# A change to a kernel

A Trainium2 kernel in Tile for eight cores. Each change is traced through the code before it is run; then its result is given, and at the end why.

## The inputs

From the reference program:

~~~python
D_MODEL = 2048
BATCH = 1
SEQ = 256
DEPTH = 1
CONV_DIM = D_MODEL
CONV_WIDTH = 3
GDN_K_HEADS = 16
GDN_V_HEADS = 32
GDN_K_DIM = D_MODEL // GDN_K_HEADS
GDN_V_DIM = D_MODEL // GDN_V_HEADS
GDN_QK_WIDTH = GDN_K_HEADS * GDN_K_DIM
GDN_V_WIDTH = GDN_V_HEADS * GDN_V_DIM
GDN_CONV_WIDTH = 4
GDN_CHUNK = 64
FOX_HEADS = 16
FOX_DIM = D_MODEL // FOX_HEADS
FOX_WIDTH = FOX_HEADS * FOX_DIM
Q_BLOCK = 128
D_FF = 4 * D_MODEL
LN_EPS = 1e-5
NORM_EPS = 1e-6
DEEPNORM_ALPHA = (2 * DEPTH) ** 0.25
DEEPNORM_BETA = (8 * DEPTH) ** -0.25
SPLIT_SIZES = (CONV_DIM, CONV_DIM, CONV_DIM,
               GDN_QK_WIDTH, GDN_QK_WIDTH, GDN_V_WIDTH, GDN_V_WIDTH,
               GDN_V_HEADS, GDN_V_HEADS,
               FOX_WIDTH, FOX_WIDTH, FOX_WIDTH, FOX_HEADS,
               D_MODEL, D_MODEL, D_MODEL)
IN_WIDTH = sum(SPLIT_SIZES)
kernel_name = 'hybrid_conv_gdn_fox_gated_merge_deepnorm_adaln'
~~~

The reference program's inputs, by name, type and shape, before any split over the cores:

~~~text
x: bfloat16 [1, 256, 2048]
c: bfloat16 [1, 2048]
w_ada: bfloat16 [1, 2048, 12288]
b_ada: bfloat16 [1, 12288]
w_in: bfloat16 [1, 2048, 26704]
conv_w: bfloat16 [1, 3, 2048]
gdn_conv_w: bfloat16 [1, 4, 6144]
gdn_a_log: bfloat16 [1, 32]
gdn_dt_bias: bfloat16 [1, 32]
gdn_norm_w: bfloat16 [1, 64]
fox_f_bias: bfloat16 [1, 16]
w_branch_a: bfloat16 [1, 2048, 2048]
w_branch_b: bfloat16 [1, 2048, 2048]
w_branch_c: bfloat16 [1, 2048, 2048]
w_o: bfloat16 [1, 2048, 2048]
ln1_g: bfloat16 [1, 2048]
ln1_b: bfloat16 [1, 2048]
w_ff1: bfloat16 [1, 2048, 8192]
w_ff2: bfloat16 [1, 8192, 2048]
ln2_g: bfloat16 [1, 2048]
ln2_b: bfloat16 [1, 2048]
~~~

## The kernel

This version passes the check below. Parts that the changes do not touch are left out, as marked.

~~~python
import itertools
import numpy as np
import ml_dtypes
from concourse import mybir, bass
BF = mybir.dt.bfloat16
FP = mybir.dt.float32
ACT = mybir.ActivationFunctionType
ALU = mybir.AluOpType
AX = mybir.AxisListType
G8 = [list(range(8))]
ALPHA = 2.0 ** 0.25
LEVELS = [2, 4, 8, 16, 32, 64]
SEC = dict(cb=0, cc=2048, ch=4096, gq=6144, gk=8192, gv=10240, gz=12288, gate=14336,
           fq=14400, fk=16448, fv=18496, ff=20544, ma=20560, mb=22608, mc=24656)
def input_shard_spec():
    s = ("core_a", "core_b", "hbm")
    return {
        "w_branch_a": (None, None, s), "w_branch_b": (None, None, s), "w_branch_c": (None, None, s),
        "w_o": (None, None, s), "w_ff1": (None, None, s), "w_ff2": (None, s, None),
        "conv_w": (None, None, s), "gdn_a_log": (None, s), "gdn_dt_bias": (None, s),
        "fox_f_bias": (None, s), "ln1_g": (None, s), "ln1_b": (None, s),
    }
def _consts():
    i = np.arange(128)
    r, c = i[:, None], i[None, :]
    low1 = ((r // 2 == c // 2) & (r % 2 == 1) & (c % 2 == 0)).astype(np.float32)
    b = [-low1, -low1.T]
    for n in LEVELS:
        m = ((r // (2 * n) == c // (2 * n)) & ((r // n) % 2 == 1) & ((c // n) % 2 == 0)).astype(np.float32)
        b.append(-m.T)
    b.append((r == c // 16) * 1.0)
    cb = np.stack(b, 1).astype(ml_dtypes.bfloat16)
    cf = ((r % 16 == c % 16) / 2048.0).astype(np.float32)
    return cb, cf
def kernel(tc, ins, outs):
    nc = tc.nc
    V, S, P, T = nc.vector, nc.scalar, nc.gpsimd, nc.tensor
    cbn, cfn = _consts()
    cb_d = nc.inline_tensor(cbn, name="cb_d")
    cf_d = nc.inline_tensor(cfn, name="cf_d")
    cs_d = nc.inline_tensor((np.arange(256)[None, :] - 112 == np.arange(128)[:, None] % 16).astype(ml_dtypes.bfloat16), name="cs_d")
    with tc.sbuf_pool(name="w", bufs=10) as wp, tc.sbuf_pool(name="k", bufs=1) as kp, tc.sbuf_pool(name="b", bufs=5) as bp, \
            tc.sbuf_pool(name="t", bufs=2) as tp, tc.psum_pool(name="mm", bufs=4) as mp, \
            tc.psum_pool(name="ms", bufs=3) as sp:
        xfull = bp.tile([128, 4256], BF, name="xfull", tag="big")[:, 0:4096].rearrange("p (n c) -> p n c", n=2)
        XQ = ((0, 4), (4, 8), (8, 12), (12, 16))
        def xload(eng, i):
            k0, k1 = XQ[i]
            eng.dma_start(out=xfull[:, :, k0 * 128:k1 * 128], in_=ins["x"][0, :, k0 * 128:k1 * 128].rearrange("(n p) c -> p n c", p=128))
        xload(S, 0)
        crow = kp.tile([16, 128], BF, name="crow")
        S.dma_start(out=crow[:], in_=ins["c"][0, :].rearrange("(k p) -> k p", p=128))
        cft = kp.tile([128, 5, 128], FP, name="cft")
        TRI = cft[:, 0, :]
        pid = nc.sync.partition_id()
        pida = nc.scalar.partition_id()
        gate = [None]
        def behind(ins):
            if gate[0] is not None:
                tc.add_manual_dep(ins.ins, gate[0].ins.name,
                                  mybir.DependencyInfo(mybir.DependencyClass.Sync, mybir.DependencyReason.DATA), reason="exchange first")
            return ins
        flight = []
        def wdma(out, src, depth=3):
            ins = behind(nc.sync.dma_start(out=out, in_=src))
            if len(flight) >= depth:
                tc.add_manual_dep(ins.ins, flight[-depth].ins.name,
                                  mybir.DependencyInfo(mybir.DependencyClass.Sync, mybir.DependencyReason.DATA), reason="bounded stream")
            flight.append(ins)
        def follow(ins):
            tc.add_manual_dep(ins.ins, flight[-2].ins.name,
                              mybir.DependencyInfo(mybir.DependencyClass.Sync, mybir.DependencyReason.DATA), reason="in the stream's order")
            return ins
        def wslot(src, name, gates=None, pieces=((0, 8), (8, 16)), depth=3):
            t = wp.tile([128, 16, 256], BF, name=name, tag="w")
            sr = src.rearrange("(kt p) c -> p kt c", p=128)
            for i, (k0, k1) in enumerate(pieces):
                if gates is not None:
                    gate[0] = gates[i]
                wdma(t[:, k0:k1, :], sr[:, k0:k1, :], depth)
            return t
        def mm_tile(name):
            return mp.tile([128, 512], FP, name=name, tag="mm")
        def big(name):
            return bp.tile([128, 4256], BF, name=name, tag="big")[:]
        def ms_tile(shape, dt, name):
            return sp.tile(shape, dt, name=name, tag="ms")
        def bc(ap, ax, shape):
            return ap.unsqueeze(ax).broadcast_to(shape)
        nstream = [0]
        def exchange(dst, src, hold=None, **pat):
            nstream[0] += 1
            st = f"x{nstream[0]}"
            if hold is not None:
                tc.hold_ready_signals(G8, hold, stream=st)
            with tc.collective(replica_groups=G8, shared_outs=[dst], sems=1, stream=st) as cc:
                inc = cc.remote_dma_broadcast_einops(dst, src, remote_sem=cc.sems[0], **pat)
                trig = cc.last_trigger.ins
                cc.wait_inc(cc.sems[0], inc, acquire=[dst])
            return trig
        def gather(dst, src, pat, hold=None, **kw):
            return exchange(dst, src, hold, repeat=pat, **kw)
        def alltoall(dst, src, pat, hold=None, **kw):
            return exchange(dst, src, hold, rearrange=pat, **kw)
        S.preload_act_table_set("natural_log_exp_and_others")
        w_ada = ins["w_ada"]
        def ada_src(s):
            return w_ada[0, :, bass.ds(pid * 256 + s * 2048, 256)]
        ada_t = [wp.tile([128, 16, 256], BF, name=f"ada{s}", tag="w") for s in range(2)]
        AQ = ((0, 6), (6, 11), (11, 14), (14, 16))
        for k0, k1 in AQ:
            for s in range(2):
                nc.sync.dma_start(out=ada_t[s][:, k0:k1, :], in_=ada_src(s)[k0 * 128:k1 * 128, :].rearrange("(kt p) c -> p kt c", p=128))
        w_in = ins["w_in"]
        for i in (1, 2, 3):
            xload(nc.sync, i)
        def sec_slot(nm, **kw):
            return wslot(w_in[0, :, bass.ds(pid * 256 + SEC[nm], 256)], "w_" + nm, **kw)
        wgt = kp.tile([128, 1536], BF, name="wgt", tag="MF")
        wgl = wgt[:, 0:160].rearrange("p (t c) -> p t c", t=2)
        vec = kp.tile([23, 256], BF, name="vec")
        gcst = kp.tile([128, 10], BF, name="gcst")
        normw = kp.tile([128, 64], BF, name="normw")
        S.dma_start(out=vec[0:6, :], in_=ins["b_ada"][0, :].rearrange("(s c) -> s c", s=6)[:, bass.ds(pida * 256, 256)])
        ones_b = kp.tile([128, 128], BF, name="ones_b")
        V.memset(ones_b[:], 1.0)
        onesf = kp.tile([128, 128], FP, name="onesf")
        V.memset(onesf[:], 1.0)
        ONESF = onesf[:]
        c128_b = kp.tile([128, 128], BF, name="c128_b")
        V.memset(c128_b[:], 128.0)
        kb = kp.tile([128, 4], FP, name="kb")
        for i, val in enumerate((1.0, 1e-6, 128e-6, 1e-5)):
            V.memset(kb[:, i:i + 1], val)
        epsr = kp.tile([128, 2], FP, name="epsr")
# ... lines 136 to 138 left out
        idt = kp.tile([128, 128], BF, name="idt")
        P.affine_select(out=idt[:], in_=ones_b[:], compare_op=ALU.is_equal, fill=0.0, base=0, pattern=[[-1, 128]], channel_multiplier=1)
        ident = idt[:]
        pidp = nc.gpsimd.partition_id()
        P.dma_start(out=vec[6:9, :], in_=ins["conv_w"][0, :, :])
        for s in range(3):
            P.dma_start(out=vec[9 + 4 * s:13 + 4 * s, :], in_=ins["gdn_conv_w"][0, :, bass.ds(pidp * 256 + s * 2048, 256)])
        for i, nm in enumerate(["ln1_g", "ln1_b"]):
            P.dma_start(out=vec[21 + i:22 + i, :], in_=ins[nm][:, :])
        wj = sp.tile([128, 512], FP, name="wj", tag="fx", bufs=1)
        def warm(n, src):
            for _ in range(n):
                T.matmul(wj[:, 0:src.free_size()], lhsT=ones_b[:], rhs=src, start=True, stop=True)
        def sigmoid(dst, src, p=128):
            S.activation(dst, src, ACT.Exp, scale=-1.0)
            S.activation(dst, dst, ACT.Ln, bias=ONE[0:p])
            S.activation(dst, dst, ACT.Exp, scale=-1.0)
        def rsqrt(dst, src, eps, scale=1.0):
            S.activation(dst, src, ACT.Ln, bias=eps, scale=scale)
            S.activation(dst, dst, ACT.Exp, scale=-0.5)
        cth = kp.tile([16, 128], FP, name="cth")
        sigmoid(cth[:], crow[:], 16)
        cact = kp.tile([16, 128], BF, name="cact")
        V.tensor_tensor(cact[:], cth[:], crow[:], op=ALU.mult)
        ps = ms_tile([128, 16], BF, "ct_ps")
        T.transpose(ps[:], cact[:], ident[0:16, 0:16])
        cT = kp.tile([128, 16], BF, name="cT")
        V.tensor_copy(cT[:], ps[:])
        cTf = kp.tile([128, 16], FP, name="cTf")
        V.tensor_copy(cTf[:], cT[:])
        xT = big("xT")[:, 0:4096].rearrange("p (k c) -> p k c", k=16)
        def xtrans(i):
            for k in range(XQ[i][0], XQ[i][1], 2):
                ps = (mm_tile if k % 4 else lambda nm: ms_tile([128, 512], FP, nm))("xt_ps")[:].bitcast(BF)[:, 0:512].rearrange("p (k c) -> p k c", k=2)
                for e in range(2):
                    for n in range(2):
                        T.transpose(ps[:, e, n * 128:(n + 1) * 128], xfull[:, n, (k + e) * 128:(k + e + 1) * 128], ident)
                (V.tensor_copy if k <= 4 else S.copy)(xT[:, k:k + 2, :], ps[:])
        vT = kp.tile([128, 2, 23], FP, name="vT")
        def col(t, i):
            return vT[:, t, i:i + 1]
        mloc = kp.tile([128, 4], FP, name="mloc")
        addc = kp.tile([1, 4], BF, name="addc")
        V.memset(addc[:], 0.0)
        V.memset(addc[:, 1:2], 1.0)
        V.memset(addc[:, 3:4], 1.0)
        aps = mm_tile("ada_ps")
        with tc.manual_schedule(engines={mybir.EngineType.PE}):
            T.matmul(aps[:, 0:4], lhsT=ones_b[0:1, :], rhs=addc[:], start=True, stop=False)
            xtrans(0)
# ... lines 189 to 210 left out
        mall = kp.tile([128, 8, 4], FP, name="mall")
        utr = gather(mall[:], mloc[:], "R p x -> S p R x")
        for kt in range(16):
            V.tensor_scalar(uT[:, kt, :], xT[:, kt, :], mall[:, kt // 2, 2 * (kt % 2) + 1:2 * (kt % 2) + 2], mall[:, kt // 2, 2 * (kt % 2):2 * (kt % 2) + 1],
                            op0=ALU.mult, op1=ALU.add)
        for c0, c1, nm in ((0, 4, "gdn_dt_bias"), (4, 6, "fox_f_bias"), (6, 10, "gdn_a_log")):
            behind(P.dma_start(out=gcst[:, c0:c1], in_=ins[nm][0, :].partition_broadcast(128)))
        xloc = kp.tile([128, 2, 256], FP, name="xloc")
        P.tensor_scalar(xloc[:], xT[:, bass.ds(pidp * 2, 2), :], ALPHA, None, op0=ALU.mult)
        yga = big("yga")[:, 0:4096].rearrange("p (R t c) -> p R t c", R=8, t=2)
        zgw = big("zgw").rearrange("p (k x) -> p k x", k=16)
        ygc, ygb = (big(nm)[:, 0:4096].rearrange("p (R t c) -> p R t c", R=8, t=2) for nm in ("ygc", "ygb"))
        KTS = list(range(16))
        def uk(kt):
            return uT[:, kt, :]
        cbt = kp.tile([128, 3 + len(LEVELS), 128], BF, name="cbt")
        tb2 = kp.tile([128, 2, 128], BF, name="tb2")
        def chan_mm(slot, t, rhs, name, n=256):
            ps = mm_tile(name)
            for kt in KTS:
                T.matmul(ps[:, 0:n], lhsT=slot[:, kt, t * 128:(t + 1) * 128], rhs=rhs(kt), start=kt == KTS[0], stop=kt == KTS[-1])
            return ps
        urhs = uk
        def gk_mm():
            pss = [mm_tile("gk") for _ in range(2)]
            for kt in KTS:
                for t in range(2):
                    T.matmul(pss[t][:, 0:256], lhsT=gk_slot[:, kt, t * 128:(t + 1) * 128], rhs=uk(kt), start=kt == 0, stop=kt == 15)
            return pss
        def conv_silu(nm, row0, dst):
            pss = gk_mm() if nm == "gk" else None
            slot = None if nm == "gk" else sec_slot(nm, pieces=((0, 4), (4, 8), (8, 16)) if nm == "gq" else ((0, 8), (8, 16)), depth=4 if nm == "gq" else 3)
            if nm == "gq":
                pss = [mm_tile("gq") for _ in range(2)]
                for k0 in (0, 8):
                    for t in range(2):
                        for kt in range(k0, k0 + 8):
                            T.matmul(pss[t][:, 0:256], lhsT=slot[:, kt, t * 128:(t + 1) * 128], rhs=uk(kt), start=kt == 0, stop=kt == 15)
            for t in range(2):
                ps = pss[t] if pss else chan_mm(slot, t, urhs, nm)
                acc = tp.tile([128, 256], FP, name="cacc", tag="cacc")
                S.activation(acc[:], ps[:, 0:256], ACT.Copy, scale=col(t, row0 + 3))
# ... lines 253 to 255 left out
                th = tp.tile([128, 256], FP, name="cth2", tag="cth2")
                sigmoid(th[:], acc[:])
                V.tensor_tensor(dst[:, t, :], th[:], acc[:], op=ALU.mult)
        k2 = kp.tile([128, 2, 256], BF, name="k2")
        q2 = kp.tile([128, 2, 256], BF, name="q2")
        v2 = kp.tile([128, 2, 256], BF, name="v2")
        kn = kp.tile([128, 2, 256], BF, name="kn")
        qn = kp.tile([128, 2, 256], BF, name="qn")
        def l2norm(src, dst, lw_, eps):
            sq = tp.tile([128, 2, 256], BF, name="sq", tag="sq")
            V.tensor_tensor(sq[:], src[:], src[:], op=ALU.mult)
            ps = ms_tile([128, 2, 256], FP, "l2_ps")
            T.matmul(ps[:], lhsT=lw_[:], rhs=sq[:], start=True, stop=True)
            rs = tp.tile([128, 2, 256], FP, name="rs", tag="t1", bufs=3)
            rsqrt(rs[:], ps[:], eps)
            V.tensor_tensor(dst[:], src[:], rs[:], op=ALU.mult)
        conv_silu("gk", 13, k2)
        conv_silu("gq", 9, q2)
        for c0, c1, src0 in ((0, 64, 14336), (64, 80, 20544)):
            behind(nc.sync.dma_start(out=wgl[:, :, c0:c1], in_=w_in[0, bass.ds(pid * 256, 256), src0:src0 + c1 - c0].rearrange("(t p) c -> p t c", p=128)))
        wgs = wgt[:, 160:320].rearrange("p (S t c) -> p S t c", S=8, t=2)
        for c0, n, l0 in ((0, 4, 0), (4, 4, 32), (8, 2, 64)):
            for t in range(2):
                wcp = P.tensor_copy(wgs[:, :, t, c0:c0 + n], wgl[:, t, l0:l0 + 8 * n].rearrange("p (S c) -> p S c", S=8))
                tc.add_manual_dep(wcp.ins, utr.name,
                                  mybir.DependencyInfo(mybir.DependencyClass.Sync, mybir.DependencyReason.DATA), reason="u first")
        wg = wgt[:, 320:480].rearrange("p (R x) -> p R x", R=8)
        alltoall(wg, wgs.rearrange("p S t c -> p S (t c)"), "R p S x -> S p R x", hold=utr)
        P.tensor_copy(zgw[:, :, 256:266], wg.rearrange("p R (t c) -> p (R t) c", t=2))
        l2norm(k2, kn, ones_b, E6)
        conv_silu("gv", 17, v2)
        l2norm(q2, qn, c128_b, E6Q)
        zsrc = w_in[0, :, bass.ds(pid * 256 + SEC["gz"], 256)].rearrange("(kt p) c -> p kt c", p=128)
        for k0 in (0, 8):
            wdma(zgw[:, k0:k0 + 8, 0:256], zsrc[:, k0:k0 + 8, :])
        zero = kp.tile([128, 128], FP, name="zero", tag="X0")
        P.memset(zero[:], 0.0)
        for i, (src, op, fill, pc, cm) in enumerate(((onesf, ALU.is_ge, 0.0, 1, -1), (zero, ALU.is_gt, 1e30, -1, 1),
                                                     (zero, ALU.is_ge, -1e30, 1, -1), (zero, ALU.is_ge, -1e30, -1, 1))):
            P.affine_select(out=cft[:, i, :], in_=src[:], compare_op=op, fill=fill, base=0, pattern=[[pc, 128]], channel_multiplier=cm)
        P.affine_select(out=tb2[:, 0, :], in_=ones_b[:], compare_op=ALU.is_ge, fill=0.0, base=0, pattern=[[1, 128]], channel_multiplier=-1)
        P.memset(tb2[:, 1, :], 1.0)
        follow(nc.sync.dma_start(out=cbt[:], in_=cb_d[:, :, :]))
        behind(S.dma_start(out=normw[:], in_=ins["gdn_norm_w"][0, :].partition_broadcast(128)))
        zs = kp.tile([128, 2, 4, 64], FP, name="zs")
        gs = kp.tile([128, 2, 10], FP, name="gs")
        for n in range(2):
            ps = ms_tile([128, 512], FP, "z_ps") if n else sp.tile([128, 512], FP, name="z_ps", tag="fx", bufs=1)
            for kt in KTS:
                T.matmul(ps[:, 0:266], lhsT=uk(kt)[:, n * 128:(n + 1) * 128], rhs=zgw[:, kt, :], start=kt == KTS[0], stop=kt == KTS[-1])
            V.tensor_copy(gs[:, n, :], ps[:, 256:266])
            th = tp.tile([128, 256], FP, name="zth", tag="cth2")
            sigmoid(th[:], ps[:, 0:256])
            zz = tp.tile([128, 256], FP, name="zz", tag="cacc")
            V.tensor_tensor(zz[:], th[:], ps[:, 0:256], op=ALU.mult)
            V.tensor_tensor(zs[:, n], zz[:].rearrange("p (h v) -> p h v", h=4),
                            bc(normw[:], 1, [128, 4, 64]), op=ALU.mult)
        beta = kp.tile([128, 2, 4], FP, name="beta")
        sigmoid(beta[:], gs[:, :, 0:4])
        sx = kp.tile([128, 2, 6], FP, name="sx")
        V.tensor_tensor(sx[:], gs[:, :, 4:10], bc(gcst[:, 0:6], 1, [128, 2, 6]), op=ALU.add)
        V.tensor_scalar(sx[:, :, 4:6], sx[:, :, 4:6], -1.0, None, op0=ALU.mult)
        ab = kp.tile([128, 2, 6], FP, name="ab")
        S.activation(ab[:], sx[:], ACT.Abs)
        ey = kp.tile([128, 2, 6], FP, name="ey")
        S.activation(ey[:], ab[:], ACT.Exp, scale=-1.0)
        wv = kp.tile([128, 2, 6], FP, name="wv")
        V.tensor_scalar(wv[:], ey[:], 1.0, None, op0=ALU.add)
        dv = kp.tile([128, 2, 6], FP, name="dv")
        V.tensor_scalar(dv[:], wv[:], -1.0, None, op0=ALU.add)
        e0 = kp.tile([128, 2, 6], FP, name="e0")
        V.tensor_scalar(e0[:], dv[:], 0.0, None, op0=ALU.is_equal)
        V.tensor_tensor(dv[:], dv[:], e0[:], op=ALU.add)
        V.reciprocal(dv[:], dv[:])
        V.tensor_tensor(dv[:], ey[:], dv[:], op=ALU.mult)
        lw = kp.tile([128, 2, 6], FP, name="lw")
        S.activation(lw[:], wv[:], ACT.Ln)
        V.tensor_tensor(lw[:], lw[:], e0[:], op=ALU.add)
        V.tensor_tensor(lw[:], lw[:], dv[:], op=ALU.mult)
        spl = kp.tile([128, 2, 6], FP, name="spl")
        V.scalar_tensor_tensor(spl[:], sx[:], 0.0, lw[:], op0=ALU.max, op1=ALU.add)
        ea = kp.tile([128, 4], FP, name="ea")
        S.activation(ea[:], gcst[:, 6:10], ACT.Exp)
        V.scalar_tensor_tensor(spl[:, :, 0:4], spl[:, :, 0:4], -1.0, bc(ea[:], 1, [128, 2, 4]), op0=ALU.mult, op1=ALU.mult)
        ghl = kp.tile([128, 2, 2, 6], BF, name="ghl")
        V.tensor_copy(ghl[:, 0], spl[:])
        V.tensor_tensor(ghl[:, 1], spl[:], ghl[:, 0], op=ALU.subtract)
        g = kp.tile([128, 2, 4], FP, name="g")
        V.tensor_copy(g[:], spl[:, :, 0:4])
        ps = ms_tile([128, 2, 8], FP, "gc_ps")
        T.matmul(ps[:, 0, :], lhsT=TRI, rhs=g[:], start=True, stop=True)
        T.matmul(ps[:, 1, :], lhsT=ONESF, rhs=g[:], start=True, stop=True)
        gcum = kp.tile([128, 2, 4], FP, name="gcum")
        V.tensor_copy(gcum[:], ps[:, 0, :].rearrange("p (n h) -> p n h", n=2))
        ngcum = kp.tile([128, 2, 4], FP, name="ngcum")
        V.tensor_scalar(ngcum[:], gcum[:], -1.0, None, op0=ALU.mult)
        ksd = kp.tile([128, 4], FP, name="ksd")
        V.tensor_tensor(ksd[:], ps[:, 1, 0:4], gcum[:, 0, :], op=ALU.subtract)
        S.activation(ksd[:], ksd[:], ACT.Exp)
        bge = kp.tile([128, 4], FP, name="bge")
        S.activation(bge[:], gcum[:, 1, :], ACT.Exp)
        V.tensor_tensor(bge[:], bge[:], beta[:, 1, :], op=ALU.mult)
        D = kp.tile([128, 2, 4, 128], BF, name="D")
        DT = kp.tile([128, 2, 4, 128], BF, name="DT")
        egb = kp.tile([128, 4, 128], BF, name="egb")
        for n in range(2):
            ps = ms_tile([128, 4, 128], FP, "gb_ps")
            with tc.manual_schedule(engines={mybir.EngineType.PE}):
                for h in range(4):
                    for x in range(2):
                        T.matmul(ps[:, h, :], lhsT=ghl[:, x, n, h:h + 1].broadcast_to([128, 128]), rhs=tb2[:, 0, :], start=x == 0, stop=x == 1)
            t1 = tp.tile([128, 4, 128], FP, name="t1", tag="t1", bufs=3)
            V.tensor_tensor(t1[:], ps[:], bc(cft[:, 1, :], 1, [128, 4, 128]), op=ALU.add)
            t2 = tp.tile([128, 4, 128], FP, name="t2", tag="t1", bufs=3)
            V.tensor_tensor(t2[:], ps[:], bc(cft[:, 2, :], 1, [128, 4, 128]), op=ALU.add)
            if n == 1:
                S.activation(egb[:], ps[:], ACT.Exp)
# ... lines 373 to 375 left out
        ktok = kp.tile([128, 2, 2, 128], BF, name="ktok")
        ps = ms_tile([128, 2, 2, 128], BF, "kt_ps")
# ... lines 378 to 381 left out
        ps = ms_tile([128, 2, 4, 64], BF, "vt2_ps")
# ... lines 383 to 385 left out
        Rv = kp.tile([128, 2, 4, 64], BF, name="Rv")
        V.tensor_tensor(Rv[:], ps[:], bc(beta[:], 3, [128, 2, 4, 64]), op=ALU.mult)
        Rw = kp.tile([128, 4, 128], BF, name="Rw")
        KS = kp.tile([128, 4, 128], BF, name="KS")
# ... lines 390 to 392 left out
        qdT = kp.tile([128, 2, 2, 128], BF, name="qdT")
        V.tensor_tensor(qdT[:], bc(qn[:, :, 128:256], 2, [128, 2, 2, 128]), egb[:].rearrange("p (j i) c -> p j i c", j=2), op=ALU.mult)
        INT = kp.tile([128, 2, 4, 128], BF, name="INT")
        Ys = []
        NL = {}
        X, Y = {}, {}
        for n in range(2):
            nsl = slice(n * 128, (n + 1) * 128)
            ps = ms_tile([128, 4, 128], FP, "kk_ps")
            for j in range(2):
                T.matmul(ps[:, j, :], lhsT=kn[:, j, nsl], rhs=kn[:, j, nsl], start=True, stop=True)
            for j in range(2):
                T.matmul(ps[:, 2 + j, :], lhsT=kn[:, j, nsl], rhs=qn[:, j, nsl], start=True, stop=True)
            L = kp.tile([128, 4, 128], BF, name=f"L{n}")
            for h in range(4):
                V.scalar_tensor_tensor(L[:, h, :], ps[:, h // 2, :], beta[:, n, h:h + 1], D[:, n, h, :], op0=ALU.mult, op1=ALU.mult)
            V.tensor_tensor(INT[:, n, :, :].rearrange("p (j i) c -> p j i c", j=2),
                            bc(ps[:, 2:4, :], 2, [128, 2, 2, 128]),
                            DT[:, n, :, :].rearrange("p (j i) c -> p j i c", j=2), op=ALU.mult)
            pt = ms_tile([128, 4, 128], BF, "lt_ps")
            for h in range(4):
                T.transpose(pt[:, h, :], L[:, h, :], ident)
            LT = kp.tile([128, 4, 128], BF, name=f"LT{n}")
            S.copy(LT[:], pt[:])
            X[n] = kp.tile([128, 4, 128], BF, name=f"X{n}")
            Y[n] = kp.tile([128, 4, 128], BF, name=f"Y{n}")
            V.tensor_tensor(X[n][:], L[:], bc(cbt[:, 0, :], 1, [128, 4, 128]), op=ALU.mult)
            V.tensor_tensor(X[n][:], X[n][:], bc(ident, 1, [128, 4, 128]), op=ALU.add)
            V.tensor_tensor(Y[n][:], LT[:], bc(cbt[:, 1, :], 1, [128, 4, 128]), op=ALU.mult)
            V.tensor_tensor(Y[n][:], Y[n][:], bc(ident, 1, [128, 4, 128]), op=ALU.add)
            for li in range(len(LEVELS)):
                NL[n, li] = kp.tile([128, 4, 128], BF, name=f"NL{n}_{li % 2}", tag=f"NL{n}_{li % 2}")
                P.tensor_tensor(NL[n, li][:], LT[:], bc(cbt[:, 2 + li, :], 1, [128, 4, 128]), op=ALU.mult)
        fq = kp.tile([128, 2, 256], BF, name="fq", tag="k2")
        fk = kp.tile([128, 2, 256], BF, name="fk", tag="q2")
        fv = kp.tile([128, 2, 256], BF, name="fv", tag="v2")
        slot = sec_slot("fq")
        for t in range(2):
            ps = chan_mm(slot, t, urhs, "fq_ps")
            S.activation(fq[:, t, :], ps[:, 0:256], ACT.Copy, scale=128.0 ** -0.5)
        slot = sec_slot("fk")
        for t in range(2):
            ps = chan_mm(slot, t, urhs, "fk_ps")
            S.copy(fk[:, t, :], ps[:, 0:256])
        slot = sec_slot("fv")
        for n in range(2):
            ps = mm_tile("fv_ps")
            for kt in KTS:
                T.matmul(ps[:, 0:256], lhsT=uk(kt)[:, n * 128:(n + 1) * 128], rhs=slot[:, kt, :], start=kt == KTS[0], stop=kt == KTS[-1])
            S.copy(fv[:, n, :], ps[:, 0:256])
        MF = kp.tile([128, 2, 384], FP, name="MF", tag="MF")
        for j in range(2):
            ps = sp.tile([128, 256], FP, name="fb_ps", tag="fx", bufs=1)
            for b, terms in enumerate((((0, 0),), ((0, 1), (1, 0)))):
                for n, m in terms:
                    for x in range(2):
                        T.matmul(ps[:, b * 128:(b + 1) * 128], lhsT=ghl[:, x, n, 4 + j:5 + j].broadcast_to([128, 128]), rhs=tb2[:, m, :],
                                 start=n == 0 and x == 0, stop=n == b and x == 1)
            V.tensor_tensor(MF[:, j, 0:128], ps[:, 0:128], cft[:, 3, :], op=ALU.add)
            S.copy(MF[:, j, 128:256], ps[:, 0:128])
            V.tensor_tensor(MF[:, j, 256:384], ps[:, 128:256], cft[:, 3, :], op=ALU.add)
        ycT = kp.tile([128, 2, 256], BF, name="ycT")
        for j in range(2):
            ps = sp.tile([128, 384], FP, name="s_ps", tag="fx", bufs=1)
            T.matmul(ps[:, 0:128], lhsT=fq[:, j, 0:128], rhs=fk[:, j, 0:128], start=True, stop=True)
            T.matmul(ps[:, 128:384], lhsT=fq[:, j, 128:256], rhs=fk[:, j, :], start=True, stop=True)
            s_ = tp.tile([128, 512], FP, name="s_", tag="t1", bufs=3)[:, 0:384]
            V.tensor_tensor(s_[:], ps[:], MF[:, j, :], op=ALU.add)
            mx = tp.tile([128, 2], FP, name="mx", tag="mx")
            V.tensor_reduce(mx[:, 0:1], s_[:, 0:128], axis=AX.X, op=ALU.max)
            V.tensor_reduce(mx[:, 1:2], s_[:, 128:384], axis=AX.X, op=ALU.max)
            V.tensor_scalar(mx[:], mx[:], -1.0, None, op0=ALU.mult)
            pe = tp.tile([128, 384], BF, name="pe", tag="pe")
            sm = tp.tile([128, 2], FP, name="sm", tag="sm")
            S.activation(pe[:, 0:128], s_[:, 0:128], ACT.Exp, bias=mx[:, 0:1], accum_out=sm[:, 0:1])
            S.activation(pe[:, 128:384], s_[:, 128:384], ACT.Exp, bias=mx[:, 1:2], accum_out=sm[:, 1:2])
            V.reciprocal(sm[:], sm[:])
            V.tensor_scalar(pe[:, 0:128], pe[:, 0:128], sm[:, 0:1], None, op0=ALU.mult)
            V.tensor_scalar(pe[:, 128:384], pe[:, 128:384], sm[:, 1:2], None, op0=ALU.mult)
            pt = sp.tile([128, 384], BF, name="pt_ps", tag="fx", bufs=1)
            for i in range(3):
                T.transpose(pt[:, i * 128:(i + 1) * 128], pe[:, i * 128:(i + 1) * 128], ident)
            pT = tp.tile([128, 512], BF, name="pT", tag="pT")
# ... lines 476 to 478 left out
            ps = sp.tile([128, 256], FP, name="fo_ps", tag="fx", bufs=1)
# ... lines 480 to 483 left out
        for li, b in enumerate(LEVELS):
            last = li == len(LEVELS) - 1
            def half(ap, e):
                return ap.rearrange("p h (k e b) -> p h k e b", e=2, b=b)[:, :, :, e, :]
            def packed(ps):
                return ps[:].rearrange("p h (k b) -> p h k b", b=b)
            for n in range(2):
                A = tp.tile([128, 4, 128], BF, name=f"A{n}", tag=f"A{n}")
# ... lines 492 to 495 left out
                S.copy(half(A[:], 0), packed(pa))
                if not last:
                    px = ms_tile([128, 4, 64], FP, "x_ps")
                    for h in range(4):
# ... lines 500 to 505 left out
        o = kp.tile([128, 2, 4, 64], FP, name="o")
        ps = ms_tile([128, 4, 64], FP, "u0_ps")
        for h in range(4):
            T.matmul(ps[:, h, :], lhsT=Y[0][:, h, :], rhs=Rv[:, 0, h, :], start=True, stop=True)
        u0 = kp.tile([128, 4, 64], BF, name="u0")
        V.tensor_copy(u0[:], ps[:])
        ps = ms_tile([128, 4, 64], FP, "u1_ps")
        for h in range(4):
            T.matmul(ps[:, h, :], lhsT=Y[1][:, h, :], rhs=Rv[:, 1, h, :], start=True, stop=True)
        u1 = kp.tile([128, 4, 64], FP, name="u1")
        S.copy(u1[:], ps[:])
        ps = ms_tile([128, 4, 128], FP, "wT_ps")
        for h in range(4):
            T.matmul(ps[:, h, :], lhsT=Rw[:, h, :], rhs=Y[1][:, h, :], start=True, stop=True)
        wT = kp.tile([128, 4, 128], BF, name="wT", tag="kn")
        S.copy(wT[:], ps[:])
        ps = ms_tile([128, 4, 64], FP, "s1_ps")
        for h in range(4):
            T.matmul(ps[:, h, :], lhsT=KS[:, h, :], rhs=u0[:, h, :], start=True, stop=True)
        s1 = kp.tile([128, 4, 64], BF, name="s1")
        V.tensor_copy(s1[:], ps[:])
        ps = ms_tile([128, 4, 64], FP, "o0_ps")
# ... lines 528 to 530 left out
        ps = ms_tile([128, 4, 64], FP, "ws_ps")
        for h in range(4):
            T.matmul(ps[:, h, :], lhsT=wT[:, h, :], rhs=s1[:, h, :], start=True, stop=True)
        vn = kp.tile([128, 4, 64], BF, name="vn")
        V.tensor_tensor(vn[:], u1[:], ps[:], op=ALU.subtract)
        ps = ms_tile([128, 4, 64], FP, "oq_ps")
# ... lines 537 to 539 left out
        ps = ms_tile([128, 4, 64], FP, "oi_ps")
# ... lines 541 to 543 left out
        osq = kp.tile([128, 2, 4, 64], FP, name="osq")
        S.activation(osq[:], o[:], ACT.Square)
        oss = kp.tile([128, 8], FP, name="oss")
# ... lines 547 to 549 left out
        yb = kp.tile([128, 8, 64], BF, name="yb", tag="ktok")
        V.tensor_tensor(yb[:], o[:].rearrange("p n h v -> p (n h) v"), bc(oss[:], 2, [128, 8, 64]), op=ALU.mult)
        ps = ms_tile([128, 2, 256], BF, "yb_ps")
# ... lines 553 to 555 left out
        ybT = kp.tile([128, 2, 256], BF, name="ybT", tag="qn")
        ybl = V.tensor_copy(ybT[:], ps[:])
        cbs = kp.tile([128, 2, 256], FP, name="cbs")
# ... lines 559 to 562 left out
        ccs = kp.tile([128, 2, 256], FP, name="ccs")
# ... lines 564 to 567 left out
        yaT = kp.tile([128, 2, 256], BF, name="yaT")
        slot = sec_slot("ch")
        for t in range(2):
            ps = chan_mm(slot, t, urhs, "ch_ps")
            V.tensor_tensor(ccs[:, t, :], ccs[:, t, :], ps[:, 0:256], op=ALU.mult)
            acc = tp.tile([128, 256], FP, name="cacc3", tag="cacc")
# ... lines 574 to 581 left out
        for nm in ("ma", "mc", "mb"):
            mg[nm] = kp.tile([128, 2, 256], BF, name="g_" + nm, tag={"ma": "egb", "mc": "L0", "mb": "L1"}[nm])
            slot = sec_slot(nm)
            for t in range(2):
                ps = chan_mm(slot, t, urhs, nm + "_ps")
                sgt = tp.tile([128, 256], FP, name="sgt", tag="cth2")
                S.activation(sgt[:], ps[:, 0:256], ACT.Exp, scale=-1.0)
                S.activation(sgt[:], sgt[:], ACT.Ln, bias=ONE)
                S.activation(mg[nm][:, t, :], sgt[:], ACT.Exp, scale=-1.0)
        macc = kp.tile([128, 2, 256], FP, name="macc", tag="cbs")
        mT = kp.tile([128, 2, 2, 128], BF, name="mT", tag="Rw")
        bslots = [wslot(ins[wn][0, :, :], wn) for wn in ("w_branch_c", "w_branch_a", "w_branch_b")]
        madd = kp.tile([128, 2, 4], FP, name="madd")
        wo_slot = wslot(ins["w_o"][0, :, :], "w_o")
        aslot = {s: wslot(ada_src(s), f"ada{s}") for s in (2, 3, 4, 5)}
        gacc = {s: tp.tile([128, 2, 256], FP, name="gacc", tag="t1", bufs=3) for s in (2, 4)}
        gacc[5] = kp.tile([128, 2, 256], FP, name="gacc5", tag="MF")
        ghi = {s: tp.tile([128, 2, 256], BF, name="ghi", tag="sq") for s in (2, 4)}
        ghi[5] = kp.tile([128, 2, 256], BF, name="ghi5", tag="NL0_0")
        PEK = {2: 6, 3: 16, 4: 0, 5: 0}
        def vec_gemv(eng, s, after):
            k0 = PEK[s]
            for kt in range(k0, 16):
                ga = gacc[s][:, kt % 2, :]
                if kt < k0 + 2:
                    op = eng.tensor_scalar(ga, aslot[s][:, kt, :], cTf[:, kt:kt + 1], None, op0=ALU.mult)
                    for a in after:
                        tc.add_manual_dep(op.ins, a.ins.name,
                                          mybir.DependencyInfo(mybir.DependencyClass.Sync, mybir.DependencyReason.DATA), reason="after the branches' inputs")
                else:
                    yield eng.scalar_tensor_tensor(ga, aslot[s][:, kt, :], cTf[:, kt:kt + 1], ga, op0=ALU.mult, op1=ALU.add)
            yield eng.tensor_tensor(gacc[s][:, 0, :], gacc[s][:, 0, :], gacc[s][:, 1, :], op=ALU.add)
# ... lines 614 to 617 left out
        def gemv(*secs):
            for s in secs:
                ps = ms_tile([128, 2], FP, "ada_ps")
                for t in range(2):
                    for kt in range(PEK[s]):
                        T.matmul(ps[:, t:t + 1], lhsT=aslot[s][:, kt, t * 128:(t + 1) * 128], rhs=cT[:, kt:kt + 1], start=kt == 0, stop=kt == 15)
                    for x in range(2 if PEK[s] < 16 else 0):
                        T.matmul(ps[:, t:t + 1], lhsT=ghi[s][:, x, t * 128:(t + 1) * 128], rhs=ones_b[:, 0:1], start=x == 0 and PEK[s] == 0, stop=x == 1)
                V.scalar_tensor_tensor(madd[:, :, s - 2], ps[:], 1.0 if s == 4 else 0.0, vT[:, :, s], op0=ALU.add, op1=ALU.add)
        with tc.manual_schedule(engines={mybir.EngineType.PE}):
            mgt = big("mgt")[:, 0:4096].rearrange("p (h R t c) -> p h R t c", h=2, R=8, t=2)
            mls = []
            Gp = kp.tile([128, 2], FP, name="Gp")
            g1G = kp.tile([128, 2], FP, name="g1G")
            Bp = kp.tile([128, 2], FP, name="Bp")
            xlocG = kp.tile([128, 2, 256], FP, name="xlocG", tag="ccs")
            for hf in range(2):
                hs = slice(hf * 128, hf * 128 + 128)
                with tc.manual_schedule(engines={mybir.EngineType.DVE}):
                    for bi, (nm, yg) in enumerate((("mc", ygc), ("ma", yga), ("mb", ygb))):
                        if hf == 1 and bi == 1:
                            gemv(2)
                        for t in range(2):
                            ps = chan_mm(bslots[bi], t, lambda kt: yg[:, kt // 2, kt % 2, hs], "br_" + nm, n=128)
                            if bi == 0:
                                V.tensor_tensor(macc[:, t, hs], mg[nm][:, t, hs], ps[:, 0:128], op=ALU.mult)
                                [next(side, None) for _ in range(2)]
                                continue
                            tm = tp.tile([128, 128], FP, name="tm", tag="tm")
                            V.tensor_tensor(tm[:], mg[nm][:, t, hs], ps[:, 0:128], op=ALU.mult)
                            mlast = V.tensor_tensor(mT[:, hf, t, :] if bi == 2 else macc[:, t, hs], macc[:, t, hs], tm[:], op=ALU.add)
                            if hf == 0 or bi < 2:
                                [next(side, None) for _ in range(2)]
                    mls.append(mlast)
                gather(mgt[:, hf], mT[:, hf], "R p t c -> S p R t c", hold=tb)
            gemv(4)
            V.tensor_tensor(Gp[:], vT[:, :, 21], madd[:, :, 2], op=ALU.mult)
            V.tensor_tensor(g1G[:], madd[:, :, 0], Gp[:], op=ALU.mult)
            for t in range(2):
                S.activation(xlocG[:, t, :], xloc[:, t, :], ACT.Copy, scale=Gp[:, t:t + 1])
            z = kp.tile([128, 2, 256], FP, name="z", tag="D")
            zz = kp.tile([128, 2, 2, 128], BF, name="zzs", tag="zs")
            zq = kp.tile([128, 2, 128], FP, name="zq", tag="osq")
            zG = [kp.tile([128, 2, 128 + 2 * hf], BF, name=f"zG{hf}") for hf in range(2)]
            zgb = big("zGg")
            zGg = [zgb[:, 0:2048].rearrange("p (R t c) -> p R t c", R=8, t=2), zgb[:, 2048:4128].rearrange("p (R t c) -> p R t c", R=8, t=2)]
            zls = {}
            for hf in range(2):
                hs = slice(hf * 128, hf * 128 + 128)
                for t in range(2):
                    ps = chan_mm(wo_slot, t, lambda kt: mgt[:, hf, kt // 2, kt % 2, :], "wo_ps", n=128)
                    zls[hf] = V.scalar_tensor_tensor(zG[hf][:, t, 0:128], ps[:, 0:128], g1G[:, t:t + 1], xlocG[:, t, hs], op0=ALU.mult, op1=ALU.add)
                    V.scalar_tensor_tensor(z[:, t, hs], ps[:, 0:128], madd[:, t, 0:1], xloc[:, t, hs], op0=ALU.mult, op1=ALU.add)
                P.tensor_tensor(zz[:, hf, 0, :], z[:, 0, hs], z[:, 1, hs], op=ALU.add)
                for t in range(2):
                    S.activation(zq[:, t, :], z[:, t, hs], ACT.Square)
                P.tensor_tensor(zz[:, hf, 1, :], zq[:, 0, :], zq[:, 1, :], op=ALU.add)
                ztr = gather(zGg[hf], zG[hf][:], "R p t c -> S p R t c", hold=tb)
                if hf == 0:
                    gemv(3)
                    V.tensor_tensor(Bp[:], vT[:, :, 22], madd[:, :, 2], op=ALU.mult)
                    V.tensor_tensor(Bp[:], Bp[:], madd[:, :, 1], op=ALU.add)
                    V.tensor_copy(zG[1][:, :, 128], Gp[:])
                    V.tensor_copy(zG[1][:, :, 129], Bp[:])
            xr = kp.tile([128, 2, 256], BF, name="xr", tag="qdT")
            lnb = kp.tile([128, 2, 256], FP, name="lnb", tag="o")
            xtr = []
            fin = {}
            x1b = kp.tile([128, 2, 256], BF, name="x1b", tag="KS")
            lnr = kp.tile([8, 2, 256], BF, name="lnr")
            for i, nm in enumerate(("ln2_g", "ln2_b")):
                behind(nc.sync.dma_start(out=lnr[:, i, :], in_=ins[nm][0, :].rearrange("(b c) -> b c", b=8)))
            csel = kp.tile([128, 256], BF, name="csel")
            behind(nc.sync.dma_start(out=csel[:], in_=cs_d[:, :]))
            behind(nc.sync.dma_start(out=cft[:, 4, :], in_=cf_d[:, :]))
            def late_a():
                gemv(5)
                g2d = kp.tile([128, 2, 128], BF, name="g2d", tag="LT1")
                for t in range(2):
                    V.tensor_scalar(g2d[:, t, :], ident, madd[:, t, 3:4], None, op0=ALU.mult)
                fin["g2d"] = g2d
                ps = ms_tile([128, 2, 256], FP, "lnb_ps")
                T.matmul(ps[:], lhsT=cbt[0:8, 2 + len(LEVELS), :], rhs=lnr[:], start=True, stop=True)
                S.copy(lnb[:], ps[:])
            def late_b():
                ps = ms_tile([128, 256], FP, "g2_ps")
                for t in range(2):
                    T.matmul(ps[:, t * 128:(t + 1) * 128], lhsT=ones_b[:], rhs=fin["g2d"][:, t, :], start=True, stop=True)
                S.copy(g2l[:], ps[:])
                xtr.append(gather(g2row.rearrange("p b q c -> p b (q c)"), g2l[:], "R p c -> S p R c", hold=ztr))
            def late_c():
                x1 = kp.tile([128, 2, 256], FP, name="x1", tag="DT")
                ga1 = kp.tile([128, 2, 2], FP, name="ga1")
                V.tensor_scalar(ga1[:], vT[:, :, 21:23], ALPHA, None, op0=ALU.mult)
                for t in range(2):
                    V.tensor_tensor(x1[:, t, :], z[:, t, :], mu1[:], op=ALU.subtract)
                    V.tensor_tensor(x1[:, t, :], x1[:, t, :], rs1[:], op=ALU.mult)
                    V.tensor_scalar(x1b[:, t, :], x1[:, t, :], ga1[:, t, 0:1], ga1[:, t, 1:2], op0=ALU.mult, op1=ALU.add)
            def late_d():
                xrt = kp.tile([128, 2, 256], BF, name="xrt", tag="LT0")
                ps = ms_tile([128, 2, 256], BF, "x1_ps")
                for n in range(2):
                    for t in range(2):
                        T.transpose(ps[:, n, t * 128:(t + 1) * 128], x1b[:, t, n * 128:(n + 1) * 128], ident)
                V.tensor_copy(xrt[:], ps[:])
                xtr.append(alltoall(xr[:].rearrange("p n c -> p (n c)"), xrt[:].rearrange("p n c -> p (n c)"), "R (S a) c -> S (R a) c", hold=xtr[0]))
            hl = big("hl")[:, 0:2048].rearrange("p (f c) -> p f c", f=8)
            w1, w2 = [], []
            for j in range(4):
                w1.append(wslot(ins["w_ff1"][0, :, j * 256:(j + 1) * 256], f"ff1_{j}", gates=((ul1, ul1), (mls[0], zls[0]), (zls[1], zls[1]), (zls[1], zls[1]))[j]))
            def ff1_post(ft, ps):
                cc_ = tp.tile([128, 2], FP, name="cc_", tag="cc_")
                V.tensor_scalar(cc_[:, 0:1], ps[:, 256:257], -1.0, None, op0=ALU.mult)
                V.tensor_copy(cc_[:, 1:2], ps[:, 257:258])
                u1_ = tp.tile([128, 256], FP, name="u1_", tag="cacc")
                V.scalar_tensor_tensor(u1_[:], mu1[:], cc_[:, 0:1], ps[:, 0:256], op0=ALU.mult, op1=ALU.add)
                V.tensor_tensor(u1_[:], u1_[:], rs1[:], op=ALU.mult)
                r_ = tp.tile([128, 256], FP, name="r_", tag="cth2")
                S.activation(r_[:], u1_[:], ACT.Relu, bias=cc_[:, 1:2])
                S.activation(hl[:, ft, :], r_[:], ACT.Square)
            g2l = kp.tile([128, 256], BF, name="g2l")
            g2row = big("g2row")[:, 0:2048].rearrange("p (b q c) -> p b q c", b=8, q=4)
            def ff1_mm(ps, ft, hf):
                for kt in range(16):
                    T.matmul(ps[:, hf * 128:256 + 2 * hf] if hf else ps[:, 0:128], lhsT=w1[ft // 2][:, kt, (ft % 2) * 128:(ft % 2) * 128 + 128],
                             rhs=zGg[hf][:, kt // 2, kt % 2, :], start=kt == 0, stop=kt == 15)
            st1 = kp.tile([1, 2, 512], BF, name="st1", tag="L0")
            stl = []
            def sums(hf):
                ps = ms_tile([128, 256], FP, "l1_sps")
                T.matmul(ps[0:1, :], lhsT=ones_b[:, 0:1], rhs=zz[:, hf].rearrange("p a b -> p (a b)"), start=True, stop=True)
                V.tensor_copy(st1[:, 0, hf * 256:hf * 256 + 256], ps[0:1, :])
                stl.append(V.tensor_tensor(st1[:, 1, hf * 256:hf * 256 + 256], ps[0:1, :], st1[:, 0, hf * 256:hf * 256 + 256], op=ALU.subtract))
            pss = [mm_tile("ff1_ps") for _ in range(4)]
            for hf in range(2):
                for ft in range(4):
                    if hf == 0 and ft == 1:
                        sums(0)
                    if hf == 0 and ft == 2:
                        sums(1)
                        sg1 = kp.tile([16, 512], BF, name="sg1", tag="L1")
# ... lines 759 to 761 left out
            for j in range(4):
                slot = wp.tile([128, 2, 2048], BF, name=f"ff2_{j}", tag="w")
                for t in range(2):
                    if j == 1:
                        gate[0] = stl[1]
                    wdma(slot[:, t, :], ins["w_ff2"][0, j * 256 + t * 128:j * 256 + t * 128 + 128, :])
                w2.append(slot)
            for _ in vec_gemv(V, 5, (stl[1],)):
# ... lines 770 to 772 left out
            mu1 = kp.tile([128, 256], FP, name="mu1", tag="X0")
            rs1 = kp.tile([128, 256], FP, name="rs1", tag="X1")
            va1 = kp.tile([128, 256], FP, name="va1", tag="Y0")
# ... lines 776 to 784 left out
            for ft in range(4, 8):
                ps = ms_tile([128, 512], FP, "ff1_ps") if ft == 4 else mm_tile("ff1_ps")
                for hf in range(2):
                    ff1_mm(ps, ft, hf)
# ... lines 789 to 793 left out
            pzt = wp.tile([128, 2, 4, 8, 64], BF, name="pzt", tag="w")
            rect = wp.tile([128, 2, 4, 8, 64], BF, name="rect", tag="w")
            ogt = wp.tile([128, 2, 8, 256], BF, name="ogt", tag="w")
            def ff2_step(ps, n, q, ft, bs=8, b0=0):
                rhs = w2[ft // 2][:, ft % 2, :].rearrange("p (b q c) -> p b q c", b=8, q=4)[:, b0:b0 + bs, q, :]
                T.matmul(ps[:, 0:64 * bs].rearrange("p (b c) -> p b c", b=bs), lhsT=hl[:, ft, n * 128:(n + 1) * 128], rhs=rhs, start=ft == 0, stop=ft == 7)
            def evac(ps, n, q, bs=8, b0=0):
                return V.tensor_tensor(pzt[:, n, q, b0:b0 + bs, :], ps[:, 0:64 * bs].rearrange("p (b c) -> p b c", b=bs), g2row[:, b0:b0 + bs, q, :], op=ALU.mult)
            def ff2_mm(n, q, bs=8, b0=0, mid=None):
                ps = mm_tile("ff2_ps")
                for ft in range(8):
                    ff2_step(ps, n, q, ft, bs, b0)
                    if ft == 4 and mid is not None:
                        mid()
                return evac(ps, n, q, bs, b0)
            def send(n, q0, q1):
                dst, src = (tl[:, n, q0:q1].rearrange("p q b c -> p (q b c)") for tl in (rect, pzt))
                alltoall(dst, src, "R (S a) x -> S (R a) x", hold=xtr[-1])
            state = {}
            def sum_mm(n, ps, q0, q1):
                for q in range(q0, q1):
                    cs = slice(q * 64, (q + 1) * 64)
                    for b in range(8):
                        T.matmul(ps[:, cs], lhsT=csel[:, 112 - 16 * b:240 - 16 * b], rhs=rect[:, n, q, b, :], start=b == 0, stop=b == 7)
            def summed(n, ps, q0, q1):
                if n not in state:
                    state[n] = (tp.tile([128, 256], FP, name="z2", tag="cacc"), tp.tile([128, 256], FP, name="sq_", tag="cth2"))
                z2, sq_ = state[n]
                cs = slice(q0 * 64, q1 * 64)
                st = tp.tile([128, 2], FP, name="st", tag=f"st{q0}")
                V.scalar_tensor_tensor(z2[:, cs], ps[:, cs], 1.0, xr[:, n, cs], op0=ALU.mult, op1=ALU.add, accum_out=st[:, 0:1])
                V.scalar_tensor_tensor(sq_[:, cs], z2[:, cs], 1.0, z2[:, cs], op0=ALU.mult, op1=ALU.mult, accum_out=st[:, 1:2])
                return st
            def finish(n, sts):
                z2, sq_ = state[n]
                ps = ms_tile([128, 2], FP, "st_ps")
                for i, st in enumerate(sts):
                    T.matmul(ps[:], lhsT=cft[:, 4, :], rhs=st[:], start=i == 0, stop=i == len(sts) - 1)
                mv = tp.tile([128, 2], FP, name="mv", tag="mv")
                vr = tp.tile([128, 2], FP, name="vr", tag="vr")
                with tc.manual_schedule(engines={mybir.EngineType.DVE}):
# ... lines 835 to 839 left out
                    yt = tp.tile([128, 256], BF, name="yt", tag="yt")
                    V.scalar_tensor_tensor(yt[:], sq_[:], vr[:, 1:2], lnb[:, 1, :], op0=ALU.mult, op1=ALU.add)
                return yt
            def store(n, yt, np_):
                for g_ in range(np_):
                    nb = 8 // np_
                    ps_, bs = slice(g_ * 16 * nb, (g_ + 1) * 16 * nb), slice(g_ * nb, (g_ + 1) * nb)
                    gather(ogt[:, n, bs], yt[ps_], "R (b a) c -> S (R a) b c", hold=xtr[-1], sizes={"b": nb})
                    d = (nc.sync, S)[n * (g_ % 2)].dma_start(out=outs[0][0, n * 128:(n + 1) * 128, bs.start * 256:bs.stop * 256],
                                                   in_=ogt[:, n, bs].rearrange("p b c -> p (b c)"))
                    if n == 0:
                        n0st.append(d)
            n0st = []
            late_c()
            ps0 = [(mm_tile if q < 2 else lambda nm: ms_tile([128, 512], FP, nm))("ff2_ps") for q in range(4)]
            for ft in range(6):
                for q in range(4):
# ... lines 857 to 879 left out
            for st_ in n0st:
                tc.add_manual_dep(st_.ins, last.ins.name,
                                  mybir.DependencyInfo(mybir.DependencyClass.Sync, mybir.DependencyReason.DATA), reason="exchange first")
            send(1, 3, 4)
            sp2 = ms_tile([128, 256], FP, "sum_ps")
# ... lines 885 to 890 left out
~~~

## The check

Each version is built for the chip and then run in the instruction-level simulator with its race detector on. The run must end, and the outputs must be finite and agree with the reference within bounds. A version can fail by a data race, a semaphore race, a deadlock, NaN or inf, wrong values, a read of memory that it has not written, or a refusal by the build. The simulator fills memory that was never written with NaN and refuses most reads of bytes that still belong to an earlier tile. Tile gives a tile its slot at its first write; tiles of one tag take their slots in the order in which the code first writes them, while other ready work may be reordered; a deadlock over slots is found when the kernel is built.

## Change 1, to the kernel above

~~~diff
--- before.py
+++ after.py
@@ -295,12 +295,11 @@
             P.affine_select(out=cft[:, i, :], in_=src[:], compare_op=op, fill=fill, base=0, pattern=[[pc, 128]], channel_multiplier=cm)
         P.affine_select(out=tb2[:, 0, :], in_=ones_b[:], compare_op=ALU.is_ge, fill=0.0, base=0, pattern=[[1, 128]], channel_multiplier=-1)
         P.memset(tb2[:, 1, :], 1.0)
-        follow(nc.sync.dma_start(out=cbt[:], in_=cb_d[:, :, :]))
         behind(S.dma_start(out=normw[:], in_=ins["gdn_norm_w"][0, :].partition_broadcast(128)))
         zs = kp.tile([128, 2, 4, 64], FP, name="zs")
         gs = kp.tile([128, 2, 10], FP, name="gs")
         for n in range(2):
-            ps = ms_tile([128, 512], FP, "z_ps") if n else sp.tile([128, 512], FP, name="z_ps", tag="fx", bufs=1)
+            ps = mm_tile("z_ps") if n else sp.tile([128, 512], FP, name="z_ps", tag="fx", bufs=1)
             for kt in KTS:
                 T.matmul(ps[:, 0:266], lhsT=uk(kt)[:, n * 128:(n + 1) * 128], rhs=zgw[:, kt, :], start=kt == KTS[0], stop=kt == KTS[-1])
             V.tensor_copy(gs[:, n, :], ps[:, 256:266])
@@ -431,6 +430,7 @@
             ps = chan_mm(slot, t, urhs, "fq_ps")
             S.activation(fq[:, t, :], ps[:, 0:256], ACT.Copy, scale=128.0 ** -0.5)
         slot = sec_slot("fk")
+        follow(nc.sync.dma_start(out=cbt[:], in_=cb_d[:, :, :]))
         for t in range(2):
             ps = chan_mm(slot, t, urhs, "fk_ps")
             S.copy(fk[:, t, :], ps[:, 0:256])
@@ -686,10 +686,10 @@
             x1b = kp.tile([128, 2, 256], BF, name="x1b", tag="KS")
             lnr = kp.tile([8, 2, 256], BF, name="lnr")
             for i, nm in enumerate(("ln2_g", "ln2_b")):
-                behind(nc.sync.dma_start(out=lnr[:, i, :], in_=ins[nm][0, :].rearrange("(b c) -> b c", b=8)))
+                follow(nc.sync.dma_start(out=lnr[:, i, :], in_=ins[nm][0, :].rearrange("(b c) -> b c", b=8)))
             csel = kp.tile([128, 256], BF, name="csel")
-            behind(nc.sync.dma_start(out=csel[:], in_=cs_d[:, :]))
-            behind(nc.sync.dma_start(out=cft[:, 4, :], in_=cf_d[:, :]))
+            follow(nc.sync.dma_start(out=csel[:], in_=cs_d[:, :]))
+            follow(nc.sync.dma_start(out=cft[:, 4, :], in_=cf_d[:, :]))
             def late_a():
                 gemv(5)
                 g2d = kp.tile([128, 2, 128], BF, name="g2d", tag="LT1")
~~~

### Trace

1. The hunks in order.
 - Hunk 1, first line: it removes `follow(nc.sync.dma_start(out=cbt[:], in_=cb_d[:, :, :]))`, which stood before the `z_ps` loop. It touches `cbt` [128, 9, 128] BF, pool `k`.
 - Hunk 1, second line: `z_ps` for n=1 moves from tag `ms` (bufs 3) to tag `mm` (bufs 4). n=0 stays on `fx`.
 - Hunk 2: the `cbt` DMA reappears after `slot = sec_slot("fk")`.
 - Hunk 3: four loads (two rows of `lnr`, `csel`, `cft[:, 4, :]`) change from `behind` (edge to `gate[0]`) to `follow` (edge to `flight[-2]`).

2. `z_ps` in the `mm` pool. The pools take 4 + 3 + 1 = 8 banks, as before. `mm_tile` returns [128, 512] FP, 2 KiB, one bank, the same shape as the `ms` tile. The matmuls write columns 0:266 and the readers take 256:266 and 0:256, all inside the written range. Neighbouring `mm` users in code order are the `gv` tiles from `chan_mm` and then the `fq` ones. Each `mm` tile is drained by its own readers.

3. Could the `mm` slot of n=1 close a cycle? Its readers are `gs[:, 1, :]`, the sigmoid and the multiply. They need `zgw`, `uT` and nothing from a later `mm` tile. The older `mm` holders, the `gv` tiles, are drained by `S.activation(acc[:], ps[:, 0:256], ACT.Copy, ...)` and the lines of `conv_silu` left out. With four slots, no later tile is needed to free an earlier one. Closed by those drains.

4. The moved load: who reads `cbt`, and where? The first reads are in the loop `for n in range(2):` that builds L. For n=0, `V.tensor_tensor(X[n][:], L[:], bc(cbt[:, 0, :], 1, [128, 4, 128]), op=ALU.mult)` reads block 0. Then `Y[n]` reads block 1, and for li = 0..5 `P.tensor_tensor(NL[n, li][:], LT[:], bc(cbt[:, 2 + li, :], ...))` reads blocks 2 to 7. n=1 repeats all of these. The later read is `cbt[0:8, 2 + len(LEVELS), :]`, block 8, in `late_a`.

5. Is the new place before or after that loop in the code? Order after the change: the `nsl` loop over n with X, Y and NL; then `fq = kp.tile(...)`, `slot = sec_slot("fq")`, the two `fq_ps` passes, `slot = sec_slot("fk")`, and only then the `cbt` DMA. So 2 × 8 = 16 reads of `cbt` are traced before its write. Only `late_a` comes after it.

6. Does another line fill `cbt` first? `cbt = kp.tile([128, 3 + len(LEVELS), 128], BF, name="cbt")` only names it; a tile takes its slot at its first write. No other printed line writes `cbt`, and its tag is its own with one buffer, so no earlier contents stand there under that name. The left-out ranges before the loop cannot be judged, but the passing code needed the removed line for these blocks.

7. Could the scheduler lift the DMA above the reads? Dependencies follow the order in which the code is traced. A write after a read becomes a write-after-read edge, which makes the DMA wait for the 16 reads. Reordering therefore cannot help: the reads precede the fill on every schedule. The masks are read as bytes nobody has written, so X, Y and NL would take NaN, and the check refuses the read itself before that.

8. `follow` at the two kinds of site. At the new `cbt` site `flight[-2]` is the first piece of `w_fk`. In hunk 3 the latest streamed loads are the two pieces of `ada5`, so `flight[-2]` is its first piece. That slot is the one ten `w` tiles back, `w_ma`, which is drained by the `ma` matmuls. None of these needs `csel`, `lnr` or `cft[:, 4, :]`, so no cycle forms.

9. Are the hunk 3 targets safe without `gate[0]`? `lnr` and `csel` are fresh tiles with their own tags. `cft[:, 4, :]` is disjoint from slices 0 to 3, which the affine selects and mask reads use. Their readers (`late_a`, `sum_mm`, `finish`) are traced later, and Tile supplies those waits from the writes. Closed.

10. Weighing: hunk 3 and the `z_ps` move hold up on the printed lines. The moved `cbt` load leaves its mask reads ahead of any write, on every schedule. The forecast is a failure by a read of never-written memory, met at the first `X[0]` multiply or when the builder looks for the tile's slot; NaN downstream is the lesser alternative.

Verdict before the run: it reads memory that it has not written, or goes out of bounds (chance of passing: 3 in 100).

### Result

The version read memory that it had not written, or went out of bounds.

~~~text
concourse.bass_interp.WorkerFailure: Worker process crashed during simulation: 1 (exit code 1), 2 (exit code 1), 3 (exit code 1), 4 (exit code 1), 5 (exit code 1), 6 (exit code 1), 7 (exit code 1), 8 (exit code 1)
Worker 1 raised RuntimeError: Attempt to read data for sbuf tensor cbt_353 (id: 37) accessed memory that's uninitialized
(The other workers' errors are in this exception's `raised`, and on stderr.)
~~~

## Trying a fix

Steps 4 to 7 found this fault: the message's `cbt_353` is the mask tile `cbt`, read by the X, Y and NL lines before its moved load. The fill must be traced above that loop, so both weight loads go up with it, keeping their stream order.

~~~diff
--- before.py
+++ after.py
@@ -396,4 +396,7 @@
         NL = {}
         X, Y = {}, {}
+        fq_slot = sec_slot("fq")
+        fk_slot = sec_slot("fk")
+        follow(nc.sync.dma_start(out=cbt[:], in_=cb_d[:, :, :]))
         for n in range(2):
             nsl = slice(n * 128, (n + 1) * 128)
@@ -426,10 +429,9 @@
         fk = kp.tile([128, 2, 256], BF, name="fk", tag="q2")
         fv = kp.tile([128, 2, 256], BF, name="fv", tag="v2")
-        slot = sec_slot("fq")
+        slot = fq_slot
         for t in range(2):
             ps = chan_mm(slot, t, urhs, "fq_ps")
             S.activation(fq[:, t, :], ps[:, 0:256], ACT.Copy, scale=128.0 ** -0.5)
-        slot = sec_slot("fk")
-        follow(nc.sync.dma_start(out=cbt[:], in_=cb_d[:, :, :]))
+        slot = fk_slot
         for t in range(2):
             ps = chan_mm(slot, t, urhs, "fk_ps")
~~~

All nine blocks of `cbt` are now written before the 16 mask reads and the block 8 read in `late_a`, so Tile makes each reader wait. The `w` tiles keep their first-write order, and `flight[-2]` at the load is still the first piece of `w_fk`. The hoisted loads need nothing from the mask loop, so no cycle is seen. What remains is a fault in hunk 3 or the `z_ps` move that the first one hid, which looks unlikely. Chance of passing: 93 in 100.

The patched version passed the check.

The run confirms that the patched version passes the check; it was not run on a chip. The patch cures the fault and keeps the load behind the first piece of `w_fk`, as the change had it. The X, Y and NL work now waits for a load that stands behind that piece; before the change it waited for one that stood behind the first `zgw` piece. The `z_ps` move and hunk 3 passed together with the patch, but neither was tested alone.

## Why change 1 failed

The rule comes from the order in which the code is traced: a read depends on the writes that precede it, and a later load is ordered behind the read, so it cannot feed it. Before the change the load stood ahead of the `z_ps` loop, so Tile made every mask read wait for it.

A chip would be harmed too (not run): the masks would be whatever SBUF held, so X, Y and NL would be built from arbitrary values.

The trace in hindsight. The forecast was right. Step 5 decided it, by placing the load behind the loop, with step 4's list of reads; the count of 16 holds (2 trips of 1 + 1 + 6). Step 6 left the unprinted ranges open; the result settles that none of them filled the bytes that were read. Step 10 left open whether the builder or the run would object; the run did, during simulation. Step 3 rests partly on left-out lines for the drains, and step 8 on the stream order across them. The patched version keeps `mm_tile("z_ps")` and the `follow` edges on `lnr`, `csel` and `cft[:, 4, :]`, which supports closing those doubts in the simulator.

To carry over. When a change moves the load of a constant tile later, list every read of the bytes that the load fills in code order, including reads in loops between the old place and the new, and check that the load still stands before the first one that needs its values.
